# A change to a kernel

A Trainium2 kernel in raw Bass. Each change is traced through the code before it is run; then its result is given, and at the end why.

## The inputs

From the reference program:

~~~python
D_MODEL = 1024
BATCH = 1
SEQ = 512
DEPTH = 1
N_HEADS = 8
HEAD_DIM = 64
ATTN_WIDTH = N_HEADS * HEAD_DIM
KV_LATENT = 128
IDX_HEADS = 4
IDX_DIM = 32
TOPK_MAX = 256
Q_BLOCK = 128
ATTN_SCALE = HEAD_DIM ** -0.5
IDX_W_SCALE = (IDX_HEADS ** -0.5) * (IDX_DIM ** -0.5)
POOL_WINDOWS = (2, 4, 8, 16)
POOL_GROUPS = 4
POOL_GROUP_DIM = 128
POOL_WIDTH = POOL_GROUPS * POOL_GROUP_DIM
N_EXPERTS = 32
TOP_K = 4
D_FF = D_MODEL // 2
MOE_BLOCK = 512
SWIGLU_LIMIT = 7.0
SWIGLU_ALPHA = 1.702
RMS_EPS = 1e-6
COL_WIDTHS = (ATTN_WIDTH, KV_LATENT, IDX_HEADS * IDX_DIM, IDX_DIM, IDX_HEADS, POOL_WIDTH, D_MODEL, D_MODEL)
IN_WIDTH = sum(COL_WIDTHS)
SPLIT_OFFSETS = tuple(int(v) for v in np.cumsum(COL_WIDTHS)[:-1])
kernel_name = 'hybrid_dsa_pool_moe_adaln'
_drawn_inputs = setup_inputs
def setup_inputs(seed: int = 0) -> dict:
    key = jax.random.key(seed)
    ks = jax.random.split(key, 24)
    f32 = jnp.float32
    nrm = lambda k, shp, s: jax.random.normal(k, shp, f32) * s
    D = D_MODEL
    return {
        'x': nrm(ks[0], (BATCH, SEQ, D), 1.0),
        'c': nrm(ks[1], (BATCH, D), 1.0),
        'norm1_g': 1.0 + nrm(ks[2], (DEPTH, D), 0.05),
        'norm2_g': 1.0 + nrm(ks[3], (DEPTH, D), 0.05),
        'w_ada': nrm(ks[4], (DEPTH, D, 6 * D), 0.5 * D ** -0.5),
        'b_ada': nrm(ks[5], (DEPTH, 6 * D), 0.02),
        'w_in': nrm(ks[6], (DEPTH, D, IN_WIDTH), D ** -0.5),
        'kv_norm_g': 1.0 + nrm(ks[7], (DEPTH, KV_LATENT), 0.05),
        'w_uk': nrm(ks[8], (DEPTH, KV_LATENT, N_HEADS, HEAD_DIM), HEAD_DIM ** -0.5),
        'w_uv': nrm(ks[9], (DEPTH, KV_LATENT, N_HEADS, HEAD_DIM), KV_LATENT ** -0.5),
        'w_pool': nrm(ks[10], (DEPTH, POOL_GROUPS, POOL_GROUP_DIM, POOL_GROUP_DIM), POOL_GROUP_DIM ** -0.5),
        'pool_scale': 1.0 + nrm(ks[11], (DEPTH, POOL_WIDTH), 0.1),
        'w_a_up': nrm(ks[12], (DEPTH, ATTN_WIDTH, D), ATTN_WIDTH ** -0.5),
        'w_b_up': nrm(ks[13], (DEPTH, POOL_WIDTH, D), POOL_WIDTH ** -0.5),
        'w_out': nrm(ks[14], (DEPTH, D, D), D ** -0.5),
        'w_router': nrm(ks[15], (DEPTH, D, N_EXPERTS), D ** -0.5),
        'b_router': nrm(ks[16], (DEPTH, N_EXPERTS), 0.01),
        'w_gu': nrm(ks[17], (DEPTH, N_EXPERTS, D, 2 * D_FF), D ** -0.5),
        'b_gu': nrm(ks[18], (DEPTH, N_EXPERTS, 2 * D_FF), 0.02),
        'w_down': nrm(ks[19], (DEPTH, N_EXPERTS, D_FF, D), D_FF ** -0.5),
        'b_down': nrm(ks[20], (DEPTH, N_EXPERTS, D), 0.02),
        'final_g': 1.0 + nrm(ks[21], (D,), 0.05),
    }
def setup_inputs(seed=0):
    import zlib
    import numpy as np
    out = dict(_drawn_inputs(seed))
    spreads = {}
    factors = {'norm1_g': 2.991,
     'kv_norm_g': 4.879,
     'b_router': 11.006,
     'b_gu': 8.0,
     'b_down': 23.288,
     'norm2_g': 2.769}
    for name, (base, spread) in spreads.items():
        noise = np.random.default_rng([zlib.crc32(name.encode()), seed]).standard_normal(out[name].shape)
        drawn = base * np.exp(spread * noise) if base else spread * noise
        out[name] = __import__('jax').numpy.asarray(drawn.astype(out[name].dtype))
    for name, factor in factors.items():
        out[name] = (out[name] * factor).astype(out[name].dtype)
    return out
~~~

## The kernel

This version passes the check below. Parts that the changes do not touch are left out, as marked.

~~~python
import math
from contextlib import ExitStack
import concourse.bass as bass
from concourse import mybir
from concourse.alu_op_type import AluOpType as ALU
F32 = mybir.dt.float32
BF16 = mybir.dt.bfloat16
F32R = mybir.dt.float32r
U32 = mybir.dt.uint32
ACT = mybir.ActivationFunctionType
AX = mybir.AxisListType
P = 128
T, D = 512, 1024
C = T // P
KD = D // P
H, HD = 8, 64
AW = H * HD
LAT = 128
IH, IDIM = 4, 32
PG = 4
# ... lines 21 to 34 left out
MASKED = -1e38
TAKEN = -3e38
HIDDEN = -1e30
# ... lines 38 to 40 left out
CH = 512
# ... lines 42 to 46 left out
def trunk(nc, x, c, norm1_g, norm2_g, w_ada, b_ada, w_in, kv_norm_g, w_uk, w_uv, w_pool, pool_scale,
# ... lines 48 to 50 left out
    with ctx:
        def sb(name, shape, dt=F32):
            return ctx.enter_context(nc.sbuf_tensor(name, shape, dt))
        def sem(name):
            return ctx.enter_context(nc.semaphore(name))
        h2_dram = nc.dram_tensor("h2_rows", (T, HX), F32).ap()
        y_dram = nc.dram_tensor("moe_rows", (T, D), F32).ap()
        ada_dram = nc.dram_tensor("ada_rows", (4, D), F32).ap()
        ring012 = sb("ring012", [P, 3, 4096])
        mix = sb("mix", [P, 4096])
# ... lines 61 to 70 stand in the diff
        ones = sb("ones", [P, P])
        iota = sb("iota", [P, P], BF16)
# ... lines 73 to 94 left out
        idx = sb("idx", [P, NE], U32)
# ... lines 96 to 101 left out
        ps = ctx.enter_context(nc.psum_tensor("ps", [P, 8, CH], F32))
# ... lines 103 to 106 left out
        parts.enter_context(nc.sbuf_tensor("parts_gap", [P, 4096], F32))
# ... lines 108 to 113 left out
        hT = early.enter_context(nc.sbuf_tensor("hT", [P, KD, T], F32))
        area_b = early.enter_context(nc.sbuf_tensor("area_b", [P, 4096], F32))
        area_a = early.enter_context(nc.sbuf_tensor("area_a", [P, 4096], F32))
        early.close()
        late = sb("late", [P, 4, T])
# ... lines 119 to 136 stand in the diff
        sh2b = attn[:, 2048:3072]
        g2b = attn[:, 3072:4096]
        sq = attn[:, 3072:4096]
        n2b = attn[:, 4096:5120]
        ada_half = [small[0:97:32, 0:512], small[0:97:32, 1536:2048]]
        win = attn[:, 1504:1504 + 2 * (PAD + T)].rearrange("p (i t) -> p i t", i=2)
# ... lines 143 to 150 stand in the diff
        bias_of = [maskb[:, 64 * ch * (ch + 1):64 * ch * (ch + 1) + P * (ch + 1)] for ch in range(C)]
        sh1c, A1, ss, rstd, ss2, rstd2 = (col[:, 0:8], col[:, 8:16], col[:, 16:20], col[:, 20:24],
# ... lines 153 to 158 left out
        OHE = 4
# ... lines 160 to 193 left out
        before = [None if n < FR else max(m for m in range(n) if slot_of[m] == slot_of[n])
                  for n in range(len(PIECES))]
# ... lines 196 to 201 left out
        def piece(kind, i=0):
            s = slot_of[place[kind, i]]
            src = PIECES[place[kind, i]][2]
            k, n = src.shape[1], src.shape[2]
            return ring[s][:, 0:k * n].rearrange("p (k n) -> p k n", k=k)
# ... lines 207 to 221 stand in the diff
                JOBS += [("L", 4 * g + 4 + i, "D") for i in range(4)]
            JOBS += [("O", g, "A")]
            if g < NGR - 1:
# ... lines 225 to 238 stand in the diff
                JOBS += [("ga", m + 1, "A")]
            JOBS += [("A", m, "D")]
        JOBS += [("out", 2 * ch, "D") for ch in range(C)]
        for ch in range(C):
            JOBS += [("out", 2 * ch + 1, "D")]
            if ch:
                JOBS += [("h2T", 2 * ch - 2, "A"), ("h2T", 2 * ch - 1, "A")]
            if ch > 1:
                JOBS += [("rout", ch - 2, "A")]
        JOBS += [("rout", 2, "A"), ("h2T", 6, "A"), ("h2T", 7, "A"), ("rout", 3, "A"), ("rt", 0, "D"), ("rank", 0, "D"),
                 ("ix", 0, "D"), ("ix", 1, "D")]
        number = {(k, i): n for n, (k, i, _) in enumerate(JOBS)}
        emptied = [sum(1 for j in JOBS[:n + 1] if j[2] == JOBS[n][2]) for n in range(len(JOBS))]
        def bank(kind, i=0):
            return ps[:, number[kind, i] % 8, :]
        piece_in = [sem(f"piece_in{i}") for i in range(4)]
        x_back = [sem(f"x_back{i}") for i in range(C)]
        o_hi_ok, o_lo_ok = sem("o_hi_ok"), sem("o_lo_ok")
        o_used = sem("o_used")
        h_hi_ok, h_lo_ok = sem("h_hi_ok"), sem("h_lo_ok")
# ... lines 259 to 262 left out
        job_done = sem("job_done")
        by_act, by_vec = sem("by_act"), sem("by_vec")
        c_in, x_in, sv_in, kvg_in = sem("c_in"), sem("x_in"), sem("sv_in"), sem("kvg_in")
        uk_in, uv_in, pool_in, wr_in, bg_in = (sem("uk_in"), sem("uv_in"), sem("pool_in"),
# ... lines 267 to 283 left out
        mask_ok, oh_ok, oh_used, idx_ok = sem("mask_ok"), sem("oh_ok"), sem("oh_used"), sem("idx_ok")
# ... lines 285 to 293 left out
        xh_ok, xl_ok = sem("xh_ok"), sem("xl_ok")
# ... lines 295 to 301 left out
        ov_ta, ov_at, ov_dn, ov_y, ov_add = (sem("ov_" + n) for n in ("ta", "at", "dn", "y", "add"))
# ... lines 303 to 311 left out
        def spread(row, n=D):
# ... lines 313 to 342 left out
        def front_came(eng, kind, i=0):
# ... lines 344 to 373 left out
        def _(sp):
# ... lines 375 to 408 left out
            sp.wait_ge(job_done, number["out", 2 * C - 2] + 1)
# ... lines 410 to 419 left out
            sp.wait_ge(job_done, number["rout", C - 1] + 1)
# ... lines 421 to 466 left out
        def _(pool):
            chain = [0]
            def link(ins):
                chain[0] += 1
                ins.then_inc(pool_chain, 1)
                pool.wait_ge(pool_chain, chain[0])
# ... lines 473 to 475 left out
            link(nc.gpsimd.memset(ident[:, :], 0.0))
# ... lines 477 to 483 stand in the diff
            link(nc.gpsimd.memset(bias_of[0], 0.0))
            nc.gpsimd.affine_select(out=bias_of[0], in_=bias_of[0], compare_op=ALU.is_ge, fill=HIDDEN,
                                    base=0, pattern=[[-1, P]], channel_multiplier=1)
            nc.gpsimd.affine_select(out=tri[:, :], in_=onesb[:, :], compare_op=ALU.is_gt, fill=0.0,
# ... lines 488 to 502 left out
            nc.gpsimd.memset(lg[:, :, :], MASKED)
            nc.gpsimd.memset(apad[:, :, 0:PAD], 0.0)
            nc.gpsimd.memset(win[:, :, 0:PAD], 0.0)
            nc.gpsimd.drain().then_inc(consts, 1)
# ... lines 507 to 515 stand in the diff
            last.then_inc(cnt_ok, 1)
            pool.wait_ge(icnt_ok, 1)
# ... lines 518 to 522 left out
            for n in range(block_no["pool", 2]):
                block_low(n)
# ... lines 525 to 532 stand in the diff
                    link(nc.gpsimd.tensor_tensor(dst[:, PAD:PAD + T], src[:, PAD:PAD + T],
                                                 src[:, PAD - span:PAD - span + T], ALU.add))
                    src, span, n = dst, 2 * span, n + 1
                link(nc.gpsimd.tensor_tensor(dT[:, g, 0:PAD], src[:, PAD:2 * PAD], icnt[:, g, :], ALU.mult))
# ... lines 537 to 541 left out
            pool.wait_ge(job_done, number["z", PG - 1] + 1)
            for half in range(2):
                pool.dma_start(ada_half[half],
                               b_ada[0, 2 * D:6 * D].rearrange("(r a n) -> r a n", r=4, a=2)[:, half, :]
# ... lines 546 to 552 stand in the diff
            link(nc.gpsimd.tensor_scalar(braw[:, DFF:2 * DFF], braw[:, DFF:2 * DFF], 1.0, 0.0, ALU.add, ALU.add))
            link(nc.gpsimd.tensor_copy(b3, braw))
# ... lines 555 to 562 left out
            pool.wait_ge(by_vec, emptied[number["row", 11]])
# ... lines 564 to 571 left out
            pool.wait_ge(job_done, number["A", KD - 1] + 1)
            link(nc.gpsimd.memset(XG[:, :, :], 0.0))
            for ch in range(C):
                pool.wait_ge(h2_ok, ch + 1)
                pool.dma_start(rows(h2_dram)[:, ch, 0:D], h2[:, ch, :]).then_inc(h2_out, 16)
                pool.wait_ge(by_vec, emptied[number["out", 2 * ch + 1]])
# ... lines 578 to 581 left out
            pool.dma_start(rows(h2_dram)[:, :, D:HX], wts[:, :, :]).then_inc(wt_out, 16)
# ... lines 583 to 599 left out
            def wait_apart(s_, value):
                pool.wait_ge(s_, value)
                pool.sem_inc(pool_steps, 1)
            def gather_ahead(e, b):
                wait_apart(wc_ok, e + 1)
                nc.gpsimd.tensor_copy(iug[:, b:b + 1], idx[:, bass.ds(e + 2, 1)]).then_inc(iug_ok, 1)
                wait_apart(iug_ok, e + 1)
                gather(b, xg_in[b])
            def add_rows(e, b, first=False):
                if not first:
                    wait_apart(y_added, e * 16)
                nc.gpsimd.tensor_copy(ius[:, b:b + 1], idx[:, bass.ds(e, 1)]).then_inc(ius_ok, 1)
# ... lines 612 to 640 left out
        def _(act):
            chain = [0]
            def link(ins):
                chain[0] += 1
                ins.then_inc(act_chain, 1)
                act.wait_ge(act_chain, chain[0])
            def job(kind, i=0):
                act.wait_ge(job_done, number[kind, i] + 1)
                return bank(kind, i)
# ... lines 650 to 655 left out
            nc.scalar.activation(ss, ss, ACT.Sqrt, scale=1.0 / D, bias=eps).then_inc(ss_ok, 1)
# ... lines 657 to 660 left out
            for i in range(8):
                ch, half = i // 2, i % 2
                nc.scalar.activation(hT[:, 4 * half:4 * half + 4, ch * P:(ch + 1) * P],
                                     job("xT", i).rearrange("p (k t) -> p k t", k=4), ACT.Copy).then_inc(by_act, 1)
            def ada_copy(j):
                nc.scalar.activation(acc[j], job("ada", j), ACT.Copy).then_inc(by_act, 1)
# ... lines 667 to 673 left out
            def block_high(n):
# ... lines 675 to 678 left out
                nc.scalar.activation(wb_hl[:, buffer_of(BLOCKS[n]), 0, :, :], block_w(n), ACT.Copy).then_inc(b_hi_ok, 1)
            act.wait_ge(job_done, number["ada", 3] + 1)
            block_high(block_no["q", 0])
            block_high(block_no["q", 1])
            for ch in range(C):
                link(nc.scalar.activation(ckv[:, ch, :], job("tok", ch)[:, 0:LAT], ACT.Square,
# ... lines 685 to 691 stand in the diff
                                     ACT.Copy).then_inc(by_act, 1)
            relus = [0]
            def index_chunk(ch):
                n = P * (ch + 1)
                for h in range(IH):
# ... lines 697 to 699 left out
                    nc.scalar.activation(relu[:, relus[0] % 2, 0:n], src[:, 0:n], ACT.Relu).then_inc(by_act, 1)
                    relus[0] += 1
            def up_high(kind, m):
                front_came(act, "wb" if kind == "B" else "wa")
                buffer_free(act, (kind, m))
# ... lines 705 to 717 stand in the diff
                block_high(block_no["pool", g] + 2)
                if g == 1:
# ... lines 720 to 728 left out
                                         bias=am[:, 1, s:s + 1], accum_out=am[:, 2, s:s + 1]).then_inc(exp_ok, 1)
            def gate_b(g):
# ... lines 731 to 736 stand in the diff
                ch, hh = g // 2, g % 2
                n = P * (ch + 1)
                for i in range(4):
                    src = job("PT", 4 * g + i)
                    nc.scalar.activation(pT[:, 0:ch + 1, i, :], src[:, 0:n].rearrange("p (s q) -> p s q", q=P),
                                         ACT.Copy).then_inc(by_act, 1)
                if g == NGR - 1:
                    act.wait_ge(job_done, number["L", 4 * NGR - 1] + 1)
                    for k in range(PG):
                        last = nc.scalar.activation(zo_hl[:, 0, k, :], zT[:, k, :], ACT.Copy)
                    last.then_inc(zo_hi_ok, 1)
                    up_high("B", 0)
# ... lines 749 to 756 stand in the diff
                if g == 0:
# ... lines 758 to 767 stand in the diff
                up_high("B", m)
            block_high(block_no["ga", 0])
            block_high(block_no["ga", 1])
            act.wait_ge(job_done, number["B", KD - 1] + 1)
# ... lines 772 to 774 left out
            for m in range(KD):
                src = job("ga", m)
                if m >= 2:
                    act.wait_ge(by_vec, emptied[number["A", m - 2]])
                nc.scalar.activation(relu[:, m % 2, :], src, ACT.Tanh, scale=0.5).then_inc(by_act, 1)
                up_high("A", m)
                block_high(block_no["ga", m] + 2)
            def hi_part(n, buf, part):
                if not isinstance(n, int) or n >= NG:
                    act.wait_ge(granule_used, n - NG + 1)
                nc.scalar.activation(whl[:, buf, 0, :], part, ACT.Copy).then_inc(hi_ok, 1)
# ... lines 786 to 794 left out
            for k in range(KD):
                front_came(act, "wo", 0)
                act.wait_ge(by_vec, emptied[number["A", k]])
                buffer_free(act, ("merged", k))
                nc.scalar.activation(merged_part(k, 0), mT[:, k, :], ACT.Copy)
                nc.scalar.activation(w_out_part(k, 0), piece("wo", 0)[:, k, :], ACT.Copy).then_inc(o_hi_ok, 1)
            def h2T_copy(ch):
                for half in range(2):
                    nc.scalar.activation(h2T[:, 4 * half:4 * half + 4, ch * P:(ch + 1) * P],
                                         job("h2T", 2 * ch + half).rearrange("p (k t) -> p k t", k=4),
                                         ACT.Copy).then_inc(by_act, 1)
            def logits(ch):
                act.wait_ge(wr_in, 32)
                nc.scalar.activation(lgT[:, ch * P:(ch + 1) * P], job("rout", ch)[0:NE, 0:P], ACT.Identity,
                                     bias=br[:, 0:1]).then_inc(by_act, 1)
            for ch in range(C):
                act.wait_ge(by_vec, emptied[number["out", 2 * ch + 1]])
# ... lines 812 to 826 left out
            def xgT_copy(ok):
                nc.scalar.activation(xgT[:, 0:4, :], turned(4), ACT.Copy)
                nc.scalar.activation(xgT[:, 4:8, :], turned(5), ACT.Copy).then_inc(ok, 1)
            def rows_high(e):
                act.wait_ge(tx_done, e + 1)
                nc.scalar.activation(xhl[:, 0, 0:4, :], turned(4), ACT.Copy)
                nc.scalar.activation(xhl[:, 0, 4:8, :], turned(5), ACT.Copy).then_inc(xh_ok, 1)
            def gate_sigmoid(e):
                act.wait_ge(granule_used, up_at(e, KD))
                nc.scalar.activation(th, ps[0:slots, 0, :], ACT.Sigmoid, scale=ALPHA).then_inc(th_ok, 1)
            def token_weights(e, b):
                nc.scalar.activation(WC[0:slots, b:b + 1], XG[0:slots, b, bass.ds(e + D, 1)], ACT.Copy).then_inc(wc_ok, 1)
            def actT_copy(e):
                act.wait_ge(ta_done, e + 1)
                nc.scalar.activation(actT[:, KFR:KF, :], turned(6)[:, KFR:KF, :], ACT.Copy).then_inc(actT_ok, 1)
# ... lines 842 to 870 left out
            nc.scalar.activation(combine[P - NE:P, :], ps[P - NE:P, 7, :], ACT.Copy).then_inc(wtT_ok, 1)
# ... lines 872 to 874 left out
            with act.If(most > slots):
                with act.Fori(0, OVER) as r:
                    with act.Fori(0, NE) as e:
# ... lines 878 to 881 left out
                        nc.scalar.activation(th, ps[0:slots, 0, :], ACT.Sigmoid, scale=ALPHA).then_inc(ov_th, 1)
                        act.wait_ge(ov_ta, n + 1)
                        nc.scalar.activation(actT[:, :, :], turned(6), ACT.Copy).then_inc(ov_at, 1)
                        nc.scalar.activation(WC[0:slots, 0:1], XG[0:slots, 0, bass.ds(e + D, 1)], ACT.Copy).then_inc(ov_wc, 1)
# ... lines 886 to 893 left out
        def _(dve):
            chain = [0]
            def link(ins):
                chain[0] += 1
                ins.then_inc(dve_chain, 1)
                dve.wait_ge(dve_chain, chain[0])
            def job(kind, i=0):
                dve.wait_ge(job_done, number[kind, i] + 1)
                return bank(kind, i)
# ... lines 903 to 906 left out
            v.tensor_scalar(cnd[:, 2, :], cnd[:, 1, :], 0.5 / 32, None, ALU.mult).then_inc(c_ok, 1)
            dve.wait_ge(ss_ok, 1)
            v.reciprocal(rstd, ss).then_inc(rstd_ok, 1)
            v.tensor_copy(svT[:, :], job("sv")[:, 0:28]).then_inc(by_vec, 1)
# ... lines 911 to 913 left out
            v.scalar_tensor_tensor(out=A1, in0=A1, scalar=1.0, in1=svT[:, 16:24], op0=ALU.add,
                                   op1=ALU.mult).then_inc(by_vec, 1)
            dve.wait_ge(by_vec, emptied[number["adac", 0]])
            dve.wait_ge(by_act, emptied[number["xT", 7]])
# ... lines 918 to 923 left out
            last.then_inc(h_lo_ok, 1)
            dve.wait_ge(kvg_in, 16)
            for ch in range(C):
                b_ = job("tok", ch)
                dve.wait_ge(ss2_ok, ch + 1)
                if ch >= 2:
                    dve.wait_ge(job_done, number["tr", ch - 2] + 1)
# ... lines 931 to 934 left out
                v.tensor_copy(qk[:, ch % 2, P:2 * P].rearrange("p (a d) -> p a d", a=IH),
                              b_[:, 2 * P:2 * P + IDIM].rearrange("p (a d) -> p a d", a=1).broadcast_to([P, IH, IDIM]))
                v.tensor_scalar(wi[:, ch, :], b_[:, 2 * P + IDIM:2 * P + IDIM + IH], IDX_SCALE, None,
                                ALU.mult).then_inc(by_vec, 1)
            dve.wait_ge(by_vec, emptied[number["tok", C - 1]])
# ... lines 940 to 946 stand in the diff
                    w = wi[:, ch, h:h + 1]
# ... lines 948 to 954 stand in the diff
                    dve.wait_ge(relu_used, relus[0])
                s = to
                link(v.tensor_tensor(s[:, n - P:n], s[:, n - P:n], causal[:, :], ALU.add))
                if apart:
                    return
                take_best(s, K_SEL // 8)
                link(v.tensor_scalar(bias_of[ch], s, 2 * MASKED, HIDDEN, ALU.is_gt, ALU.mult))
            def take_best(s, times):
                for _ in range(times):
                    link(v.max(out=top8[:, :], in_=s))
                    link(v.match_replace(out=s, in_to_replace=top8[:, :], in_values=s, imm_value=TAKEN))
            dve.wait_ge(consts, 2)
# ... lines 967 to 981 stand in the diff
                for i in range(4):
                    s = 4 * g + i
                    if g:
                        dve.wait_ge(job_done, number["PT", s - 4] + 1)
                    v.tensor_tensor_reduce(out=Lt[:, i, 0:n], in0=job("L", s)[:, 0:n], in1=bias_of[ch], scale=1.0,
                                           scalar=-3.0e38, op0=ALU.add, op1=ALU.max,
                                           accum_out=am[:, 0, s:s + 1]).then_inc(by_vec, 1)
                    dve.wait_ge(by_vec, emptied[number["L", s]])
                    v.tensor_scalar(am[:, 1, s:s + 1], am[:, 0, s:s + 1], -SCALE, None, ALU.mult).then_inc(max_ok, 1)
# ... lines 991 to 995 left out
            def up_low(kind, m):
                dve.wait_ge(u_hi_ok, (KD if kind == "A" else 0) + m + 1)
                at = buffer_of((kind, m))
# ... lines 999 to 1006 left out
            for g in range(NGR):
                n = P * (g // 2 + 1)
                for i in range(4):
# ... lines 1010 to 1012 left out
                    v.tensor_scalar(Lt[:, i, 0:n], Lt[:, i, 0:n], am[:, 3, s:s + 1], None,
                                    ALU.mult).then_inc(prob_ok, 1)
                if g == 2:
# ... lines 1016 to 1021 stand in the diff
                    zo_low(zT, 1)
# ... lines 1023 to 1031 stand in the diff
                v.scalar_tensor_tensor(out=mT[:, m, :], in0=mT[:, m, :], scalar=1.0, in1=b_, op0=ALU.add,
                                       op1=ALU.mult).then_inc(by_vec, 1)
                if m < KD - 2:
# ... lines 1035 to 1042 stand in the diff
                dve.wait_ge(o_hi_ok, k + 1)
                v.tensor_tensor(merged_part(k, 1), mT[:, k, :], merged_part(k, 0), ALU.subtract)
                v.tensor_tensor(w_out_part(k, 1), piece("wo", 0)[:, k, :], w_out_part(k, 0),
                                ALU.subtract).then_inc(o_lo_ok, 1)
            for m in range(KD):
# ... lines 1048 to 1054 left out
                dve.wait_ge(by_act, emptied[number["ga", m]])
# ... lines 1056 to 1096 left out
            dve.wait_ge(by_vec, emptied[number["out", 2 * C - 1]])
            h2_rows(C - 1)
            v.tensor_copy(lg[:, :, 0:NE], job("rt")[:, 0:C * NE].rearrange("p (c e) -> p c e", c=C)).then_inc(by_vec, 1)
            dve.wait_ge(by_vec, emptied[number["rt", 0]])
# ... lines 1101 to 1103 left out
            v.tensor_scalar(nm1[:, :], m8[:, :, 0], -1.0, None, ALU.mult).then_inc(nm_ok, 1)
# ... lines 1105 to 1255 left out
            def result(ch):
                dve.wait_ge(ss4_ok, ch + 1)
                link(v.reciprocal(rstd4[:, ch:ch + 1], ss4[:, ch:ch + 1]))
                v.scalar_tensor_tensor(out=res[:, ch, :], in0=Yin[:, ch, :], scalar=rstd4[:, ch:ch + 1], in1=fgb,
                                       op0=ALU.mult, op1=ALU.mult).then_inc(res_ok, 1)
# ... lines 1261 to 1270 left out
        def _(pe):
            mm = nc.tensor.matmul
            def start(kind, i=0):
                n = number[kind, i]
                if n >= 8:
                    pe.wait_ge(by_act if JOBS[n - 8][2] == "A" else by_vec, emptied[n - 8])
                return bank(kind, i)
# ... lines 1278 to 1280 left out
            def chain(out_, pairs, done=None, by=1, start_=True):
                for n, (a, b) in enumerate(pairs):
                    last = mm(out_, a, b, start=(n == 0 and start_), stop=(n == len(pairs) - 1))
                if done is not None:
                    last.then_inc(done, by)
                return last
            def emptied_by(kind, i=0):
                n = number[kind, i]
                pe.wait_ge(by_act if JOBS[n][2] == "A" else by_vec, emptied[n])
            pe.wait_ge(consts, 1)
            pe.wait_ge(sv_in, 48)
            nc.tensor.transpose(start("sv")[:, 0:28], sv[:, :], ident[0:28, 0:28]).then_inc(job_done, 1)
            for i in range(8):
# ... lines 1294 to 1296 left out
                for k in range(4):
                    at = (4 * half + k) * P
                    last = nc.tensor.transpose(b_[:, k * P:(k + 1) * P], xn[:, ch, at:at + P], ident[:, :])
                last.then_inc(job_done, 1)
            def ada_part(j):
# ... lines 1302 to 1304 left out
                for k in range(KD):
                    at = 32 * (k % 4)
# ... lines 1307 to 1318 left out
            w = have("tok")
            for ch in range(C):
                b_ = start("tok", ch)
                for k in range(KD):
# ... lines 1323 to 1333 stand in the diff
                nc.tensor.transpose(b_[:, 0:P], ckv[:, ch, :], ident[:, :])
                nc.tensor.transpose(b_[:, P:2 * P], qk[:, ch % 2, 0:P], ident[:, :])
                nc.tensor.transpose(b_[:, 2 * P:3 * P], qk[:, ch % 2, P:2 * P], ident[:, :]).then_inc(job_done, 1)
            def index_chunk(ch):
                emptied_by("tr", C - 1)
                for h in range(IH):
                    b_ = start("idx", 4 * ch + h)
                    r = slice(IDIM * h, IDIM * (h + 1))
                    mm(b_[:, 0:P * (ch + 1)], qiT[r, ch * P:(ch + 1) * P], kiT[r, 0:P * (ch + 1)], start=True,
                       stop=True, tile_position=(IDIM * h, 0)).then_inc(job_done, 1)
            def by_feature_parts(kind, m):
                n = block_no[kind, m]
                b_ = start(kind, m)
                pe.wait_ge(h_lo_ok, 1)
                pe.wait_ge(b_lo_ok, n + 1)
                at = buffer_of((kind, m))
# ... lines 1350 to 1365 stand in the diff
                if m == 1:
                    ada_part(6)
            index_chunk(3)
            ada_part(7)
            def ada_sum(j):
                b_ = start("row", j)
                emptied_by("ada", j)
                mm(b_, ones[:, :], acc[j], start=True, stop=True).then_inc(job_done, 1)
            def logits(g):
                ch, hh = g // 2, g % 2
# ... lines 1376 to 1387 stand in the diff
                for i in range(4):
                    b_ = start("PT", 4 * g + i)
                    pe.wait_ge(prob_ok, 4 * g + i + 1)
                    for s in range(ch + 1):
                        last = nc.tensor.transpose(b_[:, s * P:(s + 1) * P], Lt[:, i, s * P:(s + 1) * P], ident[:, :])
                    last.then_inc(job_done, 1)
                if g < NGR - 1:
# ... lines 1395 to 1401 stand in the diff
                    pe.wait_ge(pool_in, 16)
                    for i in range(PG):
# ... lines 1404 to 1419 stand in the diff
            def branch(kind, m):
                b_ = start(kind, m)
                pe.wait_ge(zo_lo_ok, 1 if kind == "B" else 2)
                pe.wait_ge(u_lo_ok, (KD if kind == "A" else 0) + m + 1)
                at = buffer_of((kind, m))
                chain(b_, [(wb_hl[:, at, a, k, :], zo_hl[:, b, k, :]) for k in range(PG)
# ... lines 1426 to 1434 stand in the diff
                    by_feature_parts("ga", m + 1)
                branch("A", m)
            def h2_turn(ch):
                pe.wait_ge(h2_ok, ch + 1)
                for half in range(2):
                    b_ = start("h2T", 2 * ch + half)
                    for k in range(4):
                        at = (4 * half + k) * P
# ... lines 1443 to 1501 left out
            def up_parts(e, parity, lo, hi):
# ... lines 1503 to 1505 left out
                for k in range(lo, hi):
                    pe.wait_ge(lo_ok, up_at(e, k) + 1)
                    at = up_buffer(e, parity, k)
# ... lines 1509 to 1513 left out
            def places(g):
                pe.wait_ge(oh_ok, g + 1)
                for e in range(g * OHE, (g + 1) * OHE):
                    b_ = bank("ix", min(g, 1))
                    at = 3 * (e if g == 0 else e - OHE)
# ... lines 1519 to 1548 left out
            def down_parts(e, parity):
                pe.wait_ge(actT_ok, e + 1)
                pe.wait_ge(al_ok, e + 1)
                for i in range(KFR):
                    pe.wait_ge(lo_ok, down_at(e, i) + 1)
                    at = down_buffer(e, parity, i)
# ... lines 1555 to 1585 left out
            for ch in range(C):
                last = mm(ps[P - NE:P, 7, ch * P:(ch + 1) * P], wts[:, ch, :], ident[:, :], start=True, stop=True,
                          tile_position=(0, P - NE))
# ... lines 1589 to 1638 left out
~~~

## The check

Each version is built for the chip and then run in the instruction-level simulator with its race detector on. The run must end, and the outputs must be finite and agree with the reference within bounds. A version can fail by a data race, a semaphore race, a deadlock, NaN or inf, wrong values, a read of memory that it has not written, or a refusal by the build. The simulator fills memory that was never written with NaN and refuses most reads of bytes that still belong to an earlier tile.

## Change 1, to the kernel above

~~~diff
--- before.py
+++ after.py
@@ -61,10 +61,9 @@
         attn = sb("attn", [P, 5184])
         small = sb("small", [P, 2048])
         apad = sb("apad", [P, PG, PAD + T])
-        T3 = sb("T3", [P, 3, T])
-        ckv = sb("ckv", [P, C, LAT])
+        V = sb("V", [P, C, AW])
         wi = sb("wi", [P, C, IH])
-        uvp = sb("uvp", [P, H, P])
+        uvp = sb("uvp", [P, 2, AW])
         maskb = sb("maskb", [P, 1280])
         icnt = sb("icnt", [P, PG, PAD])
         ident = sb("ident", [P, P])
@@ -119,18 +118,19 @@
         xhl = sb("xhl", [P, 2, KD, slots], F32R)
         ahl = sb("ahl", [P, 2, KFR, slots], F32R)
         whl = sb("whl", [P, NG, 2, D], F32R)
-        q_latT = hT
+        T3 = V[:, 0:3, :]
+        ckv = V[:, 3, :].rearrange("p (c l) -> p c l", c=C)
+        kT = hT[:, 0:PG, :]
         xn = area_a[:, :].rearrange("p (c d) -> p c d", c=C)
         zT = area_b[:, 0:2048].rearrange("p (g t) -> p g t", g=PG)
         qT = area_b[:, 2048:4096].rearrange("p (g t) -> p g t", g=PG)
-        dT = qT
+        dT = hT[:, PG:2 * PG, :]
         h2 = area_a[:, :].rearrange("p (c d) -> p c d", c=C)
         acc_in = mix[:, :].rearrange("p (j n) -> p j n", j=8)
         acc = [acc_in[:, j, :] if j < 8 else dT[:, j - 8, :] for j in range(12)]
         mT = mix[:, :].rearrange("p (k t) -> p k t", k=KD)
         h2T = hT
         pT = attn[:, 0:2048].rearrange("p (s h q) -> p s h q", s=C, h=4)
-        o_latT = attn[:, 2048:3072].rearrange("p (h q) -> p h q", h=H)
         Lt = attn[:, 3072:5120].rearrange("p (i s) -> p i s", i=4)
         g1b = attn[:, 0:1024]
         A2b = attn[:, 1024:2048]
@@ -143,8 +143,8 @@
         oT = apad[:, :, PAD:PAD + T]
         ckvT, qiT, kiT = (T3[:, i, :] for i in range(3))
         qk = area_b[:, 0:512].rearrange("p (i t) -> p i t", i=2)
-        uk = small[:, 0:512]
-        ukT = area_b[:, 512:1024].rearrange("p (i t) -> p i t", i=4)
+        uk = area_b[:, 512:1024]
+        uv = uvp[:, 0, :]
         wpool = small[:, 1536:2048].rearrange("p (g d) -> p g d", g=PG)
         relu = small[:, 512:1536].rearrange("p (i s) -> p i s", i=2)
         score = small[:, 0:512]
@@ -207,15 +207,14 @@
         JOBS = ([("sv", 0, "D")]
                 + [("xT", i, "A") for i in range(8)]
                 + [("ada", j, "A") for j in range(4)] + [("adac", 0, "D")]
-                + [("tok", i, "D") for i in range(C)] + [("uk", 0, "A")] + [("tr", i, "A") for i in range(C)]
-                + [("idx", 4 + i, "A") for i in range(4)]
+                + [("tok", i, "D") for i in range(C)] + [("tr", i, "A") for i in range(C)]
+                + [("idx", 4 + i, "A") for i in range(4)] + [("kT", a, "A") for a in range(PG)]
                 + [("q", 0, "A"), ("q", 1, "A"), ("ada", 4, "A"), ("q", 2, "A"), ("q", 3, "A"), ("ada", 5, "A")]
-                + [("qlat", h, "A") for h in range(H)]
                 + [("idx", 8 + i, "A") for i in range(4)]
                 + [("pool", 0, "A"), ("pool", 1, "A"), ("ada", 6, "A"), ("pool", 2, "A"), ("pool", 3, "A")]
                 + [("idx", 12 + i, "A") for i in range(4)] + [("ada", 7, "A")])
         NGR = 2 * C
-        JOBS += [("L", i, "D") for i in range(4)] + [("gb", 0, "A")]
+        JOBS += [("L", i, "D") for i in range(4)] + [("V", s_, "A") for s_ in range(C)] + [("gb", 0, "A")]
         for g in range(NGR):
             JOBS += [("PT", 4 * g + i, "A") for i in range(4)]
             if g < NGR - 1:
@@ -225,14 +224,13 @@
                 JOBS += [("gb", g + 1, "A")]
             if g == 0:
                 JOBS += [("z", i, "A") for i in range(PG)]
-            if g % 2:
-                JOBS += [("V", g // 2, "A")]
             if g == 1:
                 JOBS += [("row", j, "D") for j in range(4, 8)]
+            if g == 5:
+                JOBS += [("row", j, "D") for j in range(8, 12)]
             if g < 4:
                 JOBS += [("ada", 8 + g, "A")]
         JOBS += [("B", m, "D") for m in range(KD)]
-        JOBS += [("row", j, "D") for j in range(8, 12)]
         JOBS += [("ga", 0, "A")]
         for m in range(KD):
             if m < KD - 1:
@@ -477,7 +475,6 @@
             link(nc.gpsimd.affine_select(out=ident[:, :], in_=ident[:, :], compare_op=ALU.not_equal, fill=1.0,
                                          base=0, pattern=[[-1, P]], channel_multiplier=1))
             nc.gpsimd.drain().then_inc(consts, 1)
-            link(nc.gpsimd.memset(uvp[:, :, :], 0.0))
             link(nc.gpsimd.memset(causal[:, :], 0.0))
             nc.gpsimd.affine_select(out=causal[:, :], in_=causal[:, :], compare_op=ALU.is_ge, fill=MASKED,
                                     base=0, pattern=[[-1, P]], channel_multiplier=1)
@@ -507,9 +504,7 @@
             front_came(pool, "tok")
             pool.dma_start(uk, w_uk[0].rearrange("l h d -> l (h d)")).then_inc(uk_in, 16)
             pool.dma_start(wpool, w_pool[0].rearrange("g c d -> c g d")).then_inc(pool_in, 16)
-            for h in range(H):
-                at = HD * (h % 2)
-                pool.dma_start(uvp[:, h, at:at + HD], w_uv[0, :, h, :]).then_inc(uv_in, 16)
+            pool.dma_start(uv, w_uv[0].rearrange("l h d -> l (h d)")).then_inc(uv_in, 16)
             pool.wait_ge(consts, 2)
             for g, w in enumerate(WINDOWS):
                 last = nc.gpsimd.tensor_scalar(icnt[:, g, :], icnt[:, g, :], float(w), 0.0, ALU.min, ALU.max)
@@ -525,8 +520,6 @@
             for g, w in enumerate(WINDOWS):
                 block_low(block_no["pool", g] + 2)
                 pool.wait_ge(by_act, emptied[number["pool", g]])
-                if g == 0:
-                    pool.wait_ge(job_done, number["qlat", H - 1] + 1)
                 src, span, n = apad[:, g, :], 1, 0
                 while span < w:
                     dst = win[:, n % 2, :]
@@ -546,7 +539,7 @@
                                ).then_inc(brow_in, 16)
             for n in range(block_no["gb", 2], block_no["ga", 0]):
                 block_low(n)
-            pool.wait_ge(job_done, number["V", C - 1] + 1)
+            pool.wait_ge(job_done, number["O", NGR - 1] + 1)
             for part in range(3):
                 pool.dma_start(braw[part * NE:(part + 1) * NE, :], b_gu[0]).then_inc(bg_in, 16)
             pool.wait_ge(bg_in, 48)
@@ -685,7 +678,6 @@
                                           accum_out=ss2[:, ch:ch + 1]))
                 nc.scalar.activation(ss2[:, ch:ch + 1], ss2[:, ch:ch + 1], ACT.Sqrt, scale=1.0 / LAT,
                                      bias=eps).then_inc(ss2_ok, 1)
-            nc.scalar.activation(ukT[:, :, :].rearrange("p a l -> p (a l)"), job("uk"), ACT.Copy).then_inc(by_act, 1)
             for ch in range(C):
                 nc.scalar.activation(T3[:, :, ch * P:(ch + 1) * P],
                                      job("tr", ch)[:, 0:3 * P].rearrange("p (a t) -> p a t", a=3),
@@ -705,13 +697,14 @@
                 nc.scalar.activation(wb_hl[:, buffer_of((kind, m)), 0, 0:PG, :], up_w_block(kind, m),
                                      ACT.Copy).then_inc(u_hi_ok, 1)
             index_chunk(1)
+            act.wait_ge(h_lo_ok, 1)
+            for a in range(PG):
+                nc.scalar.activation(kT[:, a, :], job("kT", a), ACT.Copy).then_inc(by_act, 1)
             for i in range(4):
                 nc.scalar.activation(qT[:, i, :], job("q", i), ACT.Copy).then_inc(by_act, 1)
                 block_high(block_no["q", i] + 2)
                 if i % 2:
                     ada_copy(4 + i // 2)
-            for h in range(H):
-                nc.scalar.activation(q_latT[:, h, :], job("qlat", h), ACT.Copy).then_inc(by_act, 1)
             index_chunk(2)
             for g in range(PG):
                 nc.scalar.activation(apad[:, g, PAD:PAD + T], job("pool", g), ACT.Copy).then_inc(by_act, 1)
@@ -731,6 +724,9 @@
                 nc.scalar.activation(mT[:, g, :], job("gb", g), ACT.Tanh, scale=0.5).then_inc(by_act, 1)
                 if g < KD - 2:
                     block_high(block_no["gb", g + 2])
+            act.wait_ge(job_done, number["V", C - 1] + 1)
+            for s_ in range(C):
+                nc.scalar.activation(V[:, s_, :], job("V", s_), ACT.Copy).then_inc(by_act, 1)
             exponentials(0)
             gate_b(0)
             for g in range(NGR):
@@ -749,8 +745,9 @@
                     up_high("B", 1)
                 if g == 0:
                     act.wait_ge(d_ok, PG)
-                nc.scalar.activation(o_latT[:, 4 * hh:4 * hh + 4, :].rearrange("p h q -> p (h q)"),
-                                     job("O", g), ACT.Copy).then_inc(by_act, 1)
+                nc.scalar.activation(oT[:, 2 * hh:2 * hh + 2, ch * P:(ch + 1) * P],
+                                     job("O", g)[:, 0:2 * P].rearrange("p (a q) -> p a q", a=2),
+                                     ACT.Copy).then_inc(by_act, 1)
                 if g < NGR - 1:
                     exponentials(g + 1)
                     gate_b(g + 1)
@@ -758,10 +755,6 @@
                     for i in range(PG):
                         nc.scalar.activation(zT[:, i, :], job("z", i), ACT.Copy,
                                              scale=svT[:, 24 + i:25 + i]).then_inc(by_act, 1)
-                if hh:
-                    nc.scalar.activation(oT[:, :, ch * P:(ch + 1) * P],
-                                         job("V", ch).rearrange("p (a q) -> p a q", a=4),
-                                         ACT.Copy).then_inc(by_act, 1)
                 if g < 4:
                     ada_copy(8 + g)
             for m in range(2, KD):
@@ -940,7 +933,7 @@
             relus = [0]
             def select(ch, apart=False):
                 n = P * (ch + 1)
-                s = score[:, 0:n]
+                s = bias_of[ch] if apart and ch < C - 1 else score[:, 0:n]
                 for h in range(IH):
                     dve.wait_ge(by_act, emptied[number["idx", 4 * ch + h]])
                     r = relu[:, relus[0] % 2, 0:n]
@@ -948,7 +941,7 @@
                     if h == 0:
                         ins = v.tensor_scalar(s, r, w, None, ALU.mult)
                     else:
-                        to = r if apart and h == IH - 1 else s
+                        to = r if apart and ch == C - 1 and h == IH - 1 else s
                         ins = v.scalar_tensor_tensor(out=to, in0=r, scalar=w, in1=s, op0=ALU.mult, op1=ALU.add)
                     relus[0] += 1
                     ins.then_inc(relu_used, 1)
@@ -967,15 +960,15 @@
             dve.wait_ge(cnt_ok, 1)
             v.reciprocal(icnt[:, :, :], icnt[:, :, :]).then_inc(icnt_ok, 1)
             select(1)
-            select(2)
+            select(2, apart=True)
             select(3, apart=True)
             dve.drain().then_inc(select_ok, 1)
             def ada_rows(j):
                 r, half = (j - 4) // 2, (j - 4) % 2
                 row = small[32 * r:32 * r + 1, 1536 * half:1536 * half + CH]
                 v.tensor_tensor(row, job("row", j)[32 * r:32 * r + 1, :], row, ALU.add).then_inc(by_vec, 1)
-            last_scores = relu[:, 1, :]
-            TAKES = (3, 4, 3, 3, 3)
+            scores_of = {2: bias_of[2], 3: relu[:, 1, :]}
+            TAKES = ((2, 8, False), (2, 8, True), (3, 5, False), (3, 6, False), (3, 5, True))
             def maxima(g):
                 ch = g // 2
                 n = P * (ch + 1)
@@ -1016,6 +1009,9 @@
                     dve.wait_ge(brow_in, 32)
                     for j in range(4, 8):
                         ada_rows(j)
+                if g == 6:
+                    for j in range(8, 12):
+                        ada_rows(j)
                 if g < NGR - 1:
                     maxima(g + 1)
                 if g == NGR - 1:
@@ -1023,9 +1019,10 @@
                     up_low("B", 0)
                     up_low("B", 1)
                 if g < len(TAKES):
-                    take_best(last_scores, TAKES[g])
-                if g == len(TAKES) - 1:
-                    link(v.tensor_scalar(bias_of[C - 1], last_scores, 2 * MASKED, HIDDEN, ALU.is_gt, ALU.mult))
+                    sc, times, whole = TAKES[g]
+                    take_best(scores_of[sc], times)
+                    if whole:
+                        link(v.tensor_scalar(bias_of[sc], scores_of[sc], 2 * MASKED, HIDDEN, ALU.is_gt, ALU.mult))
             for m in range(KD):
                 b_ = job("B", m)
                 dve.wait_ge(by_act, emptied[number["gb", m]])
@@ -1035,8 +1032,6 @@
                     up_low("B", m + 2)
                 else:
                     block_low(m + 2 - KD)
-            for j in range(8, 12):
-                ada_rows(j)
             zo_low(oT, 2)
             up_low("A", 0)
             def merged_low(k):
@@ -1323,11 +1318,6 @@
                     pe.wait_ge(hT_ok, k + 1)
                     last = mm(b_[:, 0:TOKW], hT[:, k, ch * P:(ch + 1) * P], w[:, k, :], start=(k == 0), stop=(k == KD - 1))
                 last.then_inc(job_done, 1)
-            b_ = start("uk")
-            pe.wait_ge(uk_in, 16)
-            for i in range(4):
-                last = nc.tensor.transpose(b_[:, i * P:(i + 1) * P], uk[:, i * P:(i + 1) * P], ident[:, :])
-            last.then_inc(job_done, 1)
             for ch in range(C):
                 b_ = start("tr", ch)
                 emptied_by("tok", ch)
@@ -1350,16 +1340,13 @@
                 return chain(b_, [(wb_hl[:, at, a, k, :], h[:, k, :]) for k in range(KD)
                                   for a, h in ((0, h_hi), (0, h_lo), (1, h_hi))], job_done)
             index_chunk(1)
+            pe.wait_ge(uk_in, 16)
+            for a in range(PG):
+                mm(start("kT", a), uk[:, a * P:(a + 1) * P], ckvT, start=True, stop=True).then_inc(job_done, 1)
             for m in range(4):
                 by_feature_parts("q", m)
                 if m % 2:
                     ada_part(4 + m // 2)
-            for h in range(H):
-                b_ = start("qlat", h)
-                emptied_by("q", h // 2)
-                r = slice(HD * (h % 2), HD * (h % 2) + HD)
-                mm(b_, ukT[r, h // 2, :], qT[r, h // 2, :], start=True, stop=True,
-                   tile_position=(HD * (h % 2), 0)).then_inc(job_done, 1)
             index_chunk(2)
             for m in range(PG):
                 by_feature_parts("pool", m)
@@ -1376,12 +1363,17 @@
                 for i in range(4):
                     b_ = start("L", 4 * g + i)
                     h = 4 * hh + i
-                    emptied_by("qlat", h)
-                    mm(b_[:, 0:P * (ch + 1)], q_latT[:, h, ch * P:(ch + 1) * P], ckvT[:, 0:P * (ch + 1)], start=True,
-                       stop=True).then_inc(job_done, 1)
+                    emptied_by("kT", h // 2)
+                    emptied_by("q", h // 2)
+                    r = slice(HD * (h % 2), HD * (h % 2) + HD)
+                    mm(b_[:, 0:P * (ch + 1)], qT[r, h // 2, ch * P:(ch + 1) * P], kT[r, h // 2, 0:P * (ch + 1)], start=True,
+                       stop=True, tile_position=(HD * (h % 2), 0)).then_inc(job_done, 1)
             def gate_b(g):
                 by_feature_parts("gb", g)
             logits(0)
+            pe.wait_ge(uv_in, 16)
+            for s_ in range(C):
+                mm(start("V", s_), ckvT[:, s_ * P:(s_ + 1) * P], uv, start=True, stop=True).then_inc(job_done, 1)
             gate_b(0)
             for g in range(NGR):
                 ch, hh = g // 2, g % 2
@@ -1395,7 +1387,14 @@
                     logits(g + 1)
                 b_ = start("O", g)
                 emptied_by("PT", 4 * g + 3)
-                chain(b_, [(ckv[:, s, :], pT[:, s, :, :].rearrange("p h q -> p (h q)")) for s in range(ch + 1)], job_done)
+                emptied_by("V", C - 1)
+                for a in range(2):
+                    for s in range(ch + 1):
+                        for q in range(2):
+                            h, at = 4 * hh + 2 * a + q, HD * q
+                            last = mm(b_[at:at + HD, a * P:(a + 1) * P], V[:, s, h * HD:(h + 1) * HD], pT[:, s, 2 * a + q, :],
+                                      start=(s == 0), stop=(s == ch), tile_position=(0, at))
+                last.then_inc(job_done, 1)
                 if g < NGR - 1:
                     gate_b(g + 1)
                 if g == 0:
@@ -1404,16 +1403,11 @@
                         b_ = start("z", i)
                         pe.wait_ge(d_ok, i + 1)
                         mm(b_, wpool[:, i, :], dT[:, i, :], start=True, stop=True).then_inc(job_done, 1)
-                if hh:
-                    b_ = start("V", ch)
-                    pe.wait_ge(uv_in, 16 * H)
-                    emptied_by("O", g)
-                    for a in range(4):
-                        last = chain(b_[:, a * P:(a + 1) * P],
-                                     [(uvp[:, 2 * a + q, :], o_latT[:, 2 * a + q, :]) for q in range(2)])
-                    last.then_inc(job_done, 1)
                 if g == 1:
                     for j in range(4, 8):
+                        ada_sum(j)
+                if g == 5:
+                    for j in range(8, 12):
                         ada_sum(j)
                 if g < 4:
                     ada_part(8 + g)
@@ -1426,9 +1420,7 @@
                            for a, b in ((0, 0), (0, 1), (1, 0))], job_done)
             for m in range(KD):
                 branch("B", m)
-            for j in range(8, 12):
-                ada_sum(j)
-            emptied_by("V", C - 1)
+            emptied_by("O", NGR - 1)
             by_feature_parts("ga", 0)
             for m in range(KD):
                 if m < KD - 1:
~~~

### Trace

1. The diff in order.
 - `V` [P,4,512] replaces `T3` and `ckv`, which become views of it; `uvp` becomes [P,2,512].
 - `q_latT` and `o_latT` go. `kT` is `hT[:, 0:4]`, and `dT` moves from `qT` to `hT[:, 4:8]`.
 - `uk` moves from `small` to `area_b[:, 512:1024]`; `uv` is `uvp[:, 0]`.
 - JOBS: `uk` and `qlat` go, `kT` comes before `q`, `V` comes after the first `L`, and rows 8-11 move to g=5.
 - Pool: the memset and the `qlat` wait go, there is one `uv` DMA, and the `V` wait becomes `O`.
 - ACT: `kT` and `V` copies are added, and `O` is copied to `oT`.
 - DVE: `select(2, apart=True)`, new TAKES, rows 8-11 at g=6.
 - PE: `kT`, `V`, new logits, and new `O` in column tiles.

2. Space. T3 plus ckv was 1536+512 floats, and `V` is 2048. `uvp` was 8·128=1024, and is now 2·512=1024. Growth is zero.

3. Does the `V` copy destroy bytes still being read? `V[:,0]` is ckvT, `V[:,1:3]` is qiT and kiT, and `V[:,3]` is ckv. Readers on PE are the transposes `tr`, the idx matmuls, `kT`, and the four V matmuls. All are issued no later than V3. ACT executes `act.wait_ge(job_done, number["V", C - 1] + 1)` before the first copy. The Trainium skill's TensorE page states that matmuls complete in program order, so V3 done means all of these are done. That wait is exactly what four separate per-job waits would have lacked. O waits `emptied_by("V", C - 1)` before reading V. Closed.

4. Operands of V and kT. kT: lhsT `uk[:, a*P:(a+1)*P]` [lat 128, 128], rhs ckvT [lat, 512], giving [head-dim, token], one full bank. V: lhsT `ckvT[:, s_*P...]`, rhs uv [128,512], giving [token, 512]. `uk_in` 16 and `uv_in` 16 match one DMA each. ckvT is complete because `index_chunk(1)` has `emptied_by("tr", C - 1)`. All are legal.

5. Is hT free when kT is written? PE's tok matmuls read hT and precede the kT jobs that ACT waits on through `job("kT", a)`. DVE reads hT for the low part, and `act.wait_ge(h_lo_ok, 1)` covers that. Pool then writes `dT` in `hT[:, 4:8]` after `by_act` reaches pool 0, which ACT raises only after both waits. The removed qlat wait guarded qT, which dT no longer touches.

6. Later users of dT. acc[8..11] are dT slices. `ada_copy(8)` follows the z copies on ACT, and `job("z", 3)` means PE has read all of dT. Rows 8-11 read acc at g=5, after ada 11 at g=3, with `emptied_by("ada", j)`. h2T reuses hT only after `out`. This closes.

7. uk in `area_b[512:1024]`: who else is there? qk is 0:512, qT is 2048:4096, zT is 0:2048. z copies come at g=0, long after the kT matmuls. The old place, `small[:,0:512]`, is score, which select(1) writes before kT runs, so the move keeps them apart. The DMA is earlier than the old ukT write; no printed view uses these bytes earlier, and any other user would be in left-out lines.

8. JOBS against engines, around the first turn. Order: idx12-15, ada7, L0-3, V0-3, gb0. V0 needs the bank of idx13, V1 idx14, V2 idx15, V3 ada7; ACT empties all of those before its V3 wait. gb0 needs L0 emptied by DVE, which needs only select(3) and job L0. ACT order after that is V copies, exponentials(0), gate_b(0), matching JOBS. kT follows idx 4-7 in JOBS, PE and ACT alike. No cycle.

9. Rows at g=5. Local numbers: PT20-23 0-3, L24-27 4-7, O5 8, gb6 9, row8-11 10-13, PT24-27 14-17, L28-31 18-21. row11 waits for L25, emptied by maxima(6) in DVE's g=5 trip. L28 waits for row8, emptied in DVE's g=6 trip before maxima(7). DVE's D order is L24-27, rows, L28-31, the same as JOBS. `brow_in` 32 was already waited at g=2 and covers all four rows of both halves. Pool's later row-11 wait comes after its `O` 7 wait in program order, so its following work cannot reach attn early.

10. New O for g=0, hh=0: a=0, s=0, q=0 writes partitions 0-63, columns 0:128, from V columns of head 0 and pT slot 0; q=1 writes partitions 64-127, head 1. Middle, g=3: s=0,1 interleave the two q. Are two open groups in one bank a hazard? Per the Trainium skill's PSUM page the zero region is bank × written quadrants; q=0 owns quadrants 0-1 and q=1 owns 2-3. The a=1 start clears bits of the a=0 columns, but that group is finished and data stays. Last, g=7: h=7 goes to partitions 64-127 of block 2·1+1=3, the feature row 7·64. Tile position `(0, at)` matches the output start; K is 128, M 64.

11. The oT write at g=0 touches apad. `act.wait_ge(d_ok, PG)` stands before it, after Pool's reading of apad. The pT copy before it at g=0 fills only attn 0:512, clear of win at 1504:2560. pT is not refilled for g+1 before ACT has seen job O g.

12. Logits: K=64 row tiles alternate 0 and 64, each L in its own bank, with waits on kT and q of pair h//2. qT and kT slices share start partition. Within one group's four L jobs, different row tiles never share a bank here.

13. Selection. For ch=2, s is `bias_of[2]` = maskb[384:768], `to` stays s, causal is added, and it returns. TAKES gives chunk 2 8+8=16 and chunk 3 5+6+5=16, equal to the old 3+4+3+3+3=16. Is the bias ready? Chunk 2 finishes at g=1 and is first read by maxima(4) in trip 3; chunk 3 finishes at g=4 and is read by maxima(6) in trip 5. Chunk 3's sum lands in r for relu number 11, slot 1, which is `relu[:, 1, :]`. ACT reuses relu only for `ga`.

14. The braw wait: O7 done implies V matmuls and pT reads are done, so uvp and attn are free of PE readers. braw's own bytes are in left-out lines.

15. Weighing: no printed line fails. The riskiest access is ACT's V copy over T3 and ckv, closed by the wait for V3. The remaining doubt lies in left-out lines that might rely on the old `V` position or on area_b. The forecast is a pass.

Verdict before the run: it passes the check (chance of passing: 82 in 100).

### Result

The version failed with a data race.

~~~text
PsumBankConflict: PSUM bank conflict (core 0): PE WRITE(ps) and the earlier Activation READ(ps) both use PSUM bank 5, partitions 0-31, and nothing orders them: the earlier instruction is Activation instruction #264 and engine PE is only synchronized with Activation instructions through #262.
Prior Instruction I-1275 : ACT Activation out=[dt.float32r@xhl_set+384:[[1536, 128], [1, 384]]] in=[dt.float32@ps_set+2560:[[4096, 128], [128, 4], [1, 96]], 0, 1, 0] func=ActivationFunctionType.Copy  update:S[xh_ok]++1
Current Instruction I-4906 :  PE Matmult wait:S[oh_ok]>=4 out=[dt.float32@ps_set+2584:[[4096, 96], [1, 3]]] in=[dt.bfloat16@tokid_set:[[12, 128], [1, 3]], dt.bfloat16@attn_set+8192:[[10368, 128], [1, 96]]] start_tensor_calc=True stop_tensor_calc=False tile_size=(128, 128) tile_position=(0, 0) 
~~~

## Trying a fix

PE writes column 24 of bank 5 (2584 - 2560) after `oh_ok` 4: `places(3)`, expert 12, `at` = 3·(12 - 4). Activation #264, the `turned(5)` copy raising `xh_ok`, reads bank 5; PE has synchronized only through #262. `places` takes its bank from `number["ix", 1] % 8`. JOBS lost one `uk` and eight `qlat` and gained four `kT`; `V` and the rows only moved. Thus ix 0 and ix 1 fell from 201 and 202, banks 1 and 2, to 196 and 197, banks 4 and 5, which the expert phase uses by fixed number. The JOBS deletions set this off. A repair must restore the late jobs' residues. Dummy jobs would need real completions and emptyings; pinning only ix would leave `rt` and `rank` shifted. A uniform offset of 5 in `bank` restores them all.

~~~diff
--- before.py
+++ after.py
@@ -249,5 +249,5 @@
         emptied = [sum(1 for j in JOBS[:n + 1] if j[2] == JOBS[n][2]) for n in range(len(JOBS))]
         def bank(kind, i=0):
-            return ps[:, number[kind, i] % 8, :]
+            return ps[:, (number[kind, i] + 5) % 8, :]
         piece_in = [sem(f"piece_in{i}") for i in range(4)]
         x_back = [sem(f"x_back{i}") for i in range(C)]
~~~

Ix 0 and ix 1 return to banks 1 and 2, and every job from `ga` 0 onward regains its old bank. The offset is the same for all jobs, so numbers n and n - 8 still share a bank and `start` still waits for the right emptying; job and semaphore counts stay. Early jobs move to other banks, a risk only if left-out early lines name a bank by number. Wrong values from the new attention could still surface, but its printed indexing holds, so a pass is likely. Chance of passing: 88 in 100.

The patched version passed the check.

The patch cures the fault: the run reports no conflict between `places(3)` and the `turned(5)` copy and reaches correct outputs, though the patched version was not run on a chip. It adds no wait and gives up no part of the change. "A repair must restore the late jobs' residues" is too strong: another bank for `places`, with ordered accesses, would also answer the message.

## Why change 1 failed

Accesses by two engines to one PSUM bank and quadrant need an order, whichever columns they touch. Jobs get that order from `start`, which waits for the emptying of job n − 8. The fixed-bank copies of `rows_high` are outside `JOBS`, and the printed `places` waits only for `oh_ok`. Before the change, banks 1 and 2 kept its writes apart from those copies.

The Trainium skill's PSUM page reports TensorE writes against ScalarE reads in one bank and quadrant as a hardware error with wrong data, so a run on a chip could end with that error and wrong values; this version was not run on one.

The trace in hindsight. Step 8 treated bank assignment as a relative matter: "V0 needs the bank of idx13". Those distances are right, but the absolute bank was never recomputed, and no step visited `places`, its `bank("ix", min(g, 1))` or the fixed-bank users `turned(4)` and `turned(5)`. Step 15's "no printed line fails" therefore rested on an uncounted list. Its "remaining doubt" also looked at the position of `V` and at `area_b`, while the fault lay in the absolute bank numbers.

A count of `JOBS`, set beside the printed `rows_high` and `places`, would have raised the suspicion. It could not have settled it, because the body of `turned` and the order of the PE calls are left out.

In step 7, "which select(1) writes before kT runs" claims an order without showing a wait: `select(1)` is on DVE and `kT` on PE. The run of the patched version showed no second fault.

To carry over. When a change adds, removes or moves entries of a list whose index modulo 8 picks the PSUM bank, recount the absolute banks of every entry whose index shifts and compare them with code that uses fixed banks and does not wait through that list.
